# A change to a kernel

A Trainium2 kernel in raw Bass. Each change is traced through the code before it is run; then its result is given, and at the end why.

## The inputs

From the reference program:

~~~python
D_MODEL = 1024
BATCH = 1
SEQ = 512
DEPTH = 2
PLE_DIM = 256
EPS = 1e-6
BLOCK = 128
SB_HEADS = 8
SB_DIM = 64
SB_WIDTH = SB_HEADS * SB_DIM
HG_HEADS = 4
HG_DK = 128
HG_DV = 128
HG_QK = HG_HEADS * HG_DK
HG_V = HG_HEADS * HG_DV
HG_CHUNK = 64
AB_SPLITS = [SB_WIDTH] * 3 + [HG_QK] * 2 + [HG_V] * 2
AB_IN = sum(AB_SPLITS)
AB_OUT = SB_WIDTH + HG_V
SW_HEADS = 16
SW_KV_HEADS = 4
SW_DIM = 64
SW_GROUP = SW_HEADS // SW_KV_HEADS
WINDOW = 128
C_IN = (SW_HEADS + 2 * SW_KV_HEADS) * SW_DIM
C_OUT = SW_HEADS * SW_DIM
N_BUCKETS = 32
MAX_DISTANCE = 128
D_FF = 2816
CONV_W = 3
N_EVEN = (DEPTH + 1) // 2
N_ODD = DEPTH // 2
DEPTH_2 = 1
CHUNK = 64
Q_BLOCK = 128
DIFF_HEADS = 8
DIFF_DH = 64
DIFF_W = DIFF_HEADS * 2 * DIFF_DH
CH_HEADS = 8
CH_DH = 64
CH_W = CH_HEADS * CH_DH
CH_LEFT = 8
REL_CLIP = 128
PEER_HEADS = 8
PEER_NKEYS = 128
PEER_NEXP = PEER_NKEYS * PEER_NKEYS
PEER_DKEY = 128
PEER_TOPK = 16
PEER_BLOCK = 128
IN_COLS = sum(IN_SIZES)
_drawn_inputs = setup_inputs
def setup_inputs(seed=0):
    out = dict(first_inputs(seed))
    for name, value in second_inputs(seed + 1).items():
        if name != "x":
            out[name + "_2"] = value
    return out
def setup_inputs(seed=0):
    import zlib
    import numpy as np
    out = dict(_drawn_inputs(seed))
    spreads = {}
    factors = {'mix_norm': 3.307,
     'hg_out_norm': 5.742,
     'q_norm': 8.0,
     'k_norm': 8.0,
     'sinks': 8.0,
     'ffn_norm': 3.113,
     'ffn_conv_b': 3.078,
     'ple_norm': 8.0,
     'norm1_w_2': 6.333,
     'b_gate_2': 8.0,
     'diff_lq1_2': 8.0,
     'diff_lk1_2': 5.402,
     'diff_lq2_2': 4.599,
     'diff_lk2_2': 3.41,
     'diff_subln_w_2': 8.0,
     'chunk_rel_bias_2': 8.0,
     'norm2_w_2': 8.0,
     'peer_wq_2': 6.434,
     'peer_keys_2': 6.447,
     'peer_u_2': 7.09,
     'peer_v_2': 6.433,
     'final_norm_w_2': 2.782}
    for name, (base, spread) in spreads.items():
        noise = np.random.default_rng([zlib.crc32(name.encode()), seed]).standard_normal(out[name].shape)
        drawn = base * np.exp(spread * noise) if base else spread * noise
        out[name] = __import__('jax').numpy.asarray(drawn.astype(out[name].dtype))
    for name, factor in factors.items():
        out[name] = (out[name] * factor).astype(out[name].dtype)
    return out
~~~

## The kernel

This version passes the check below. Parts that the changes do not touch are left out, as marked.

~~~python
import math
from contextlib import ExitStack, contextmanager
import numpy as np
import concourse.bass as bass
import concourse.mybir as mybir
F32 = mybir.dt.float32
F32R = mybir.dt.float32r
U32 = mybir.dt.uint32
I32 = mybir.dt.int32
ACT = mybir.ActivationFunctionType
ALU = mybir.AluOpType
AX = mybir.AxisListType
P = 128
TOKENS = 512
BLOCKS = TOKENS // P
DENSE_BLOCKS = BLOCKS - 1
DENSE = DENSE_BLOCKS * P
D_MODEL = 1024
D_TILES = D_MODEL // P
EPS = 1e-6
RING = 2
UNROLL = 4
SLOT_TILES = 16
SLOT = SLOT_TILES * P
PIECES = 4
PIECE_TILES = SLOT_TILES // PIECES
PIECE = SLOT // PIECES
SB_HEADS, SB_DIM = 8, 64
HG_HEADS = 4
SW_HEADS, SW_KV = 16, 4
BUCKETS, WINDOW, MAX_DISTANCE = 32, 128, 128
FF_TILES = 2816 // P
CONV = 3
PLE_TILES = 2
DIFF_HEADS = 8
CH_HEADS, REL_CLIP = 8, 128
PEER_HEADS, PEER_KEYS, TOPK = 8, 128, 16
# ... lines 38 to 41 left out
BUCKET_ROWS = 2 * WINDOW + P - 1
# ... lines 43 to 102 left out
def cut(ap, start, size):
    return ap[:, bass.ds(start, size)]
def after(signals):
    return signals + 1
def over_slots(eng, first, count, step):
    rounds = count // UNROLL if count >= 2 * UNROLL else 0
    if rounds:
        with eng.Fori(0, rounds) as r:
            for j in range(UNROLL):
                step(j, r * UNROLL + j, (first + j) % RING, r * (UNROLL // RING) + (first + j) // RING)
    for j in range(UNROLL * rounds, count):
        step(j % UNROLL, j, (first + j) % RING, (first + j) // RING)
# ... lines 115 to 119 left out
def split_product(k, out, left, right, start, stop):
    for n, (a, b) in enumerate(((0, 0), (1, 0), (0, 1))):
# ... lines 122 to 126 left out
class Core:
    def __init__(self, nc, ctx, dram):
        self.nc, self.ctx, self.dram = nc, ctx, dram
        self.period = None
        self.h = self.sbuf("residual", [P, D_TILES * TOKENS])
        self.raw = self.sbuf("weights_raw", [P, RING * SLOT])
        self.ring = ctx.enter_context(nc.sbuf_tensor("weights_split", [P, RING * 2 * SLOT], F32R))
        self.arena = nc.sbuf_base
        assert self.arena % 32 == 0
        self.pointer, self.named = SMALL_AT + 512, 0
        self.consts, self.columns = self.take(CONST_N), self.take(COLUMN_N)
# ... lines 138 to 144 stand in the diff
        self.meetings = self.sem("meetings")
        self.held = self.sem("held")
        self.filled = self.sem("dense_filled")
        self.freed = {"vector": self.sem("dense_freed_vector"), "scalar": self.sem("dense_freed_scalar")}
        self.x_high, self.x_low, self.squared, self.summed, self.inverted = (
            self.sem(s) for s in ("operand_high", "operand_low", "squared", "squares_summed", "norm_inverted"))
        self.fills, self.frees, self.users, self.next_bank = 0, {"vector": 0, "scalar": 0}, {}, 0
        self.counts, self.kept = {}, {}
# ... lines 153 to 158 left out
        before = self.pointer
# ... lines 160 to 171 left out
        before = self.counts.get(name, 0)
        self.counts[name] = before + count
        return before
    def sem(self, name):
        if self.period is None:
            return self.ctx.enter_context(self.nc.semaphore(name))
        self.period_sems.append(self.period.enter_context(self.nc.semaphore(name)))
        return self.period_sems[-1]
    def lasting(self, name):
        if name not in self.kept:
            self.kept[name] = self.ctx.enter_context(self.nc.semaphore(name))
        return self.kept[name]
    def sem_from_one(self, name):
        self.from_one.append(self.sem(name))
        return self.from_one[-1]
    def plan(self, periods):
        stages, before = [], []
        for make in periods:
# ... lines 190 to 192 left out
            made = make()
# ... lines 194 to 201 left out
    def opening(cleared, from_one):
        def tensor(pe):
            for sem in cleared:
                pe.sem_clear(sem)
            for sem in from_one:
                pe.sem_inc(sem, 1)
# ... lines 208 to 230 left out
    def slot_begins(self, pe, place, turn):
        pe.wait_ge(self.weights_ready[place], turn * PIECES + PIECES)
    def piece_begins(self, pe, place, turn, piece):
        pe.wait_ge(self.weights_ready[place], turn * PIECES + piece + 1)
    def release_previous(self, matmul, place):
        matmul.then_inc(self.weights_used[(place - 1) % RING], 1)
class Bank:
    def __init__(self, k, engine, event=None, index=None):
# ... lines 239 to 243 left out
        self.before = k.users.get(index)
# ... lines 245 to 259 left out
        self.memory, self.before, self.free = k.banks[:, index, :], k.users.get(index), free
# ... lines 261 to 297 left out
class Norm:
# ... lines 299 to 301 left out
        self.rstd, self.token_deviation, self.token_rstd = common.rstd, common.token_deviation, common.token_rstd
# ... lines 303 to 311 left out
    def scalar_tile(self, act, n):
        k = self.k
        h = cut(k.h, n * 512, 512)
        k.nc.scalar.activation(self.out.high(n), h, ACT.Copy, scale=k.column(self.gain, n)).then_inc(k.x_high, 1)
# ... lines 316 to 342 left out
    def scalar_root(self, act):
        k = self.k
        self.sum_bank.await_filled(act)
        k.nc.scalar.activation(self.deviation, self.sum_bank.memory, ACT.Sqrt, bias=k.const("eps"),
                               scale=1.0 / D_MODEL).then_inc(k.freed["scalar"], 1)
        if self.by_token:
            self.token_bank.await_filled(act)
            k.nc.scalar.activation(self.token_deviation, self.token_bank.memory[:, 0:BLOCKS], ACT.Sqrt,
                                   bias=k.const("eps"), scale=1.0 / D_MODEL).then_inc(k.freed["scalar"], 1)
    def vector_invert(self, dve):
        k = self.k
        self.sum_bank.await_read(dve)
        k.nc.vector.reciprocal(self.rstd, self.deviation).then_inc(k.inverted, 1)
# ... lines 356 to 362 left out
        self.rstd = k.take(512)
# ... lines 364 to 367 left out
def load_embedding(k, layer, common):
    def scalar(act):
        act.dma_start(common.embedding.rearrange("p (c t) -> p c t", c=PLE_TILES),
                      k.dram["p"][layer]).then_inc(common.embedding_in, 16)
    return Stage(scalar=scalar, meet=False)
def first_norm(k, normed, await_columns, await_input, await_consts):
# ... lines 374 to 379 left out
    def scalar(act):
# ... lines 381 to 384 left out
        for n in range(D_TILES):
            await_input(act, n)
            a.activation(normed.out.high(n), tile(n), ACT.Copy, scale=k.column(normed.gain, n)).then_inc(k.x_high, 1)
# ... lines 388 to 405 left out
def normed_heads(k, normed, tiles, evacuate, parts, width, value_of, meet=False):
    source = normed.out
    first = k.take_tiles(tiles * D_TILES)
    banks = [Bank(k, "vector") for _ in range(2)]
# ... lines 410 to 415 left out
    def tensor(pe):
# ... lines 417 to 421 left out
        for part in range(parts):
            for k0 in range(0, D_TILES, group):
# ... lines 424 to 427 left out
                for b in range(BLOCKS):
                    if k0 == 0:
                        value_banks[part][b].await_free(pe)
# ... lines 431 to 443 left out
    def scalar(act):
        normed.scalar_root(act)
        for part in range(parts):
            for b in range(BLOCKS):
                value_banks[part][b].await_filled(act)
                k.nc.scalar.activation(value_of(part, b), value_banks[part][b].memory[:, 0:width], ACT.Copy,
                                       scale=normed.token_rstd[:, b:b + 1]).then_inc(k.freed["scalar"], 1)
    stage = Stage(tensor, vector, scalar, meet)
    stage.banks, stage.last_value = banks, value_banks[-1][-1]
# ... lines 453 to 455 left out
    banks = [Bank(k, "vector") for _ in range(D_TILES)]
# ... lines 457 to 474 left out
def feed_forward(k, layer, common, normed, after_norm):
# ... lines 476 to 479 left out
    scaled, tapped, convolved, silu_done, multiplied = (
        k.lasting("ffn_" + s) for s in ("scaled", "tapped", "convolved", "silu", "multiplied"))
    pairs_before = layer * FF_TILES
    banks = []
# ... lines 484 to 495 left out
    def vector(dve):
        v = k.nc.vector
        def scale(s):
            for half in range(2):
                bank = banks[s][half]
                bank.await_filled(dve)
                v.tensor_tensor(bank.memory, bank.memory, normed.rstd, ALU.mult).then_inc(scaled, 1)
        def convolve(s):
            for half in range(2):
                y, bank = raw[s % 2][half], banks[s][half].memory
                dve.wait_ge(tapped, 2 * pairs_before + 2 * s + half + 1)
                dve.wait_ge(scaled, 2 * pairs_before + 2 * s + half + 1)
# ... lines 508 to 535 left out
    def scalar(act):
        a = k.nc.scalar
        normed.scalar_root(act)
        def tap(s):
            for half in range(2):
                act.wait_ge(scaled, 2 * pairs_before + 2 * s + half + 1)
                if s >= 2:
                    act.wait_ge(multiplied, pairs_before + s - 1)
                a.activation(raw[s % 2][half], banks[s][half].memory, ACT.Identity,
                             bias=k.column(bias, s + half * FF_TILES),
                             scale=k.column(taps, s + (4 * FF_TILES + half * FF_TILES))).then_inc(tapped, 1)
# ... lines 547 to 549 left out
        def high(s):
            act.wait_ge(multiplied, pairs_before + s + 1)
            a.activation(act_in.high(s), banks[s][1].memory, ACT.Copy).then_inc(k.x_high, 1)
# ... lines 553 to 561 left out
def layer_embedding(k, layer, common, normed, after_norm):
    source = common.embedding
    split = Operand(k, k.take(2 * PLE_TILES * TOKENS, F32R), PLE_TILES)
    scaled, gated, mixed = (k.lasting("ple_" + s) for s in ("scaled", "gated", "mixed"))
    before = layer * D_TILES
# ... lines 567 to 569 left out
    banks = []
# ... lines 571 to 586 left out
    def vector(dve):
        v = k.nc.vector
        for n in range(PLE_TILES):
            dve.wait_ge(k.x_high, split.made_before + n + 1)
# ... lines 591 to 593 left out
        for n in range(D_TILES):
            gate, embedding = banks[n]
            gate.await_filled(dve)
            v.tensor_tensor(gate.memory, gate.memory, normed.rstd, ALU.mult).then_inc(scaled, 1)
# ... lines 598 to 607 left out
    def scalar(act):
        a = k.nc.scalar
        act.wait_ge(common.embedding_in, 16 * (layer + 1))
        for n in range(PLE_TILES):
            a.activation(split.high(n), cut(source, n * 512, 512), ACT.Copy).then_inc(k.x_high, 1)
        normed.scalar_root(act)
        for n in range(D_TILES):
            gate, embedding = banks[n]
            act.wait_ge(scaled, before + n + 1)
# ... lines 617 to 635 left out
        self.bank = Bank(self.k, "vector")
# ... lines 637 to 673 left out
def opening_layer(k, common, hn, after_norm):
# ... lines 675 to 684 left out
    with k.scope(at=X_AT):
        values_b, values_a = units(BLOCKS), units(BLOCKS)
        part, softplus, behind_0, behind_1, odd_queries = (k.take(n) for n in (1280, 1280, 256, 128, 512))
# ... lines 688 to 718 left out
    made = [Bank(k, "vector") for _ in range(3)]
# ... lines 720 to 773 left out
    def split(ap, m):
        v = ap.rearrange("p (n m) -> p n m", m=2 * m)
        return v[:, :, 0:m], v[:, :, m:2 * m]
# ... lines 777 to 1173 left out
    def scalar(act):
# ... lines 1175 to 1231 left out
        def evacuate_values(part, out):
            for b in range(BLOCKS):
                value_banks[part][b].await_filled(act)
                a.activation(out[b], value_banks[part][b].memory, ACT.Copy,
                             scale=normed.token_rstd[:, b:b + 1]).then_inc(k.freed["scalar"], 1)
# ... lines 1237 to 1295 left out
def window_layer(k, common, normed, after_norm):
# ... lines 1297 to 1323 left out
    made, sums, value_banks = [Bank(k, "vector") for _ in range(2)], [], []
# ... lines 1325 to 1491 left out
    def vector(dve):
# ... lines 1493 to 1528 left out
        def invert_half(i, half):
            dve.wait_ge(rooted, i - 1)
            part = cut(deviation, half * 256, 256)
            v.reciprocal(part, part).then_inc(inverted, 1)
        def late_keys(half):
            part = cut(first_deviation[1], half * 256, 256)
# ... lines 1535 to 1589 left out
    def scalar(act):
        a = k.nc.scalar
        def load_table(i):
            act.dma_start(cut(table, 2 * i * BAND, 2 * BAND).rearrange("p (h n) -> p h n", h=2)[:, :, 0:2 * P],
                          skewed(k.dram["window_rows"][2 * i:2 * i + 2], 2, BUCKET_ROWS, 256)).then_inc(table_in[min(i, 2)], 16)
        def opening_square(n):
            made[n].await_read(act)
            a.activation(first_squares[n], first_raw[n], ACT.Square).then_inc(squared, 1)
        def opening_root(n):
            sums[n].await_filled(act)
            a.activation(first_deviation[n], sums[n].memory, ACT.Sqrt, bias=k.const("eps"),
                         scale=1.0 / 64 if n < 2 else 1.0).then_inc(k.freed["scalar"], 1)
        def opening_value(b):
            value_banks[b].await_filled(act)
            a.activation(cut(values, b * 256, 256), value_banks[b].memory[:, 0:256], ACT.Copy,
                         scale=normed.token_rstd[:, b:b + 1]).then_inc(k.freed["scalar"], 1)
        def copy_keys(j):
            for half in range(2):
# ... lines 1608 to 1610 left out
                a.activation(cut(key_pairs[to, :], at, 512), cut(key_pairs[of, :], at, 512), ACT.Copy).then_inc(keys_copied, 1)
# ... lines 1612 to 1615 left out
        def copy(t):
# ... lines 1617 to 1620 left out
            a.activation(halves(turned[t % 3], t), halves(turn_banks[use % 2].memory, t), ACT.Copy).then_inc(copied, 1)
# ... lines 1622 to 1629 left out
        def high(i):
            act.wait_ge(attended, 4 * i + 4)
            a.activation(mixed.high(i), out_banks[i % 2].memory, ACT.Copy).then_inc(k.x_high, 1)
# ... lines 1633 to 1669 left out
def branches(k, common, normed, after_norm):
# ... lines 1671 to 1725 left out
    for t in range(LAST + 1):
# ... lines 1727 to 1730 left out
        if t >= 8 and t % 4 == 0:
            group = t // 4 - 2
            turn_uses[group] = len(turn_free)
            made = out_d.made_before + group + 1 if group < 8 else out_c.made_before + group - 8 + 1
# ... lines 1735 to 1869 left out
    def vector(dve):
# ... lines 1871 to 1894 left out
        def biased_scores(t, f):
# ... lines 1896 to 1900 left out
            v.tensor_tensor_reduce(out=buffer(t, f), in0=score_banks[f].memory[:, 0:(t % 4 + 1) * P], in1=bias_of(t, f),
                                   scale=1.0, scalar=3e38, op0=ALU.add, op1=ALU.min,
# ... lines 1903 to 1913 left out
        def evacuate_dense(n):
            out, scale = dense_place(n)
# ... lines 1916 to 1977 left out
        for n in range(D_TILES):
# ... lines 1979 to 1981 left out
            v.tensor_tensor(gate.memory, gate.memory, common.rstd, ALU.mult).then_inc(scaled_c, 1)
# ... lines 1983 to 2001 left out
    def scalar(act):
        a = k.nc.scalar
        def make_bias(head):
            if head >= 2:
                act.wait_ge(biased, 8 * (head - 1))
            a.activation(bias[head % 2], k.const("distance"), ACT.Copy,
                         scale=cut(k.const("slopes"), head, 1)).then_inc(bias_made, 1)
# ... lines 2009 to 2020 left out
        def copy(t, f):
# ... lines 2022 to 2026 left out
            a.activation(turned[number % 3][:, 0:w], turn_banks[use % 2].memory[:, 0:w], ACT.Copy).then_inc(copied, 1)
# ... lines 2028 to 2034 left out
        def high(group):
            operand, n = (out_d, group) if group < 8 else (out_c, group - 8)
            act.wait_ge(turned_up, turn_uses[group] + 1)
            a.activation(operand.high(n), turn_banks[turn_uses[group] % 2].memory, ACT.Copy,
                         scale=k.column("subln", 0) if group < 8 else 1.0).then_inc(k.x_high, 1)
        def merged_high_tile(n):
            act.wait_ge(merge_made, n + 1)
            a.activation(merged.high(n), last[n][2].memory, ACT.Copy).then_inc(k.x_high, 1)
# ... lines 2043 to 2079 left out
            after_norm.scalar_tile(act, n)
    def whole(pe):
        heads_first.tensor(pe)
        tensor(pe)
    return [Stage(whole, vector, scalar, meet=False)]
def expert_layer(k, common, normed):
    SLOTS, UNITS = PEER_KEYS // 2, 2 * PEER_KEYS
    BATCH, DEPTH, PORTION, GROUP, GROUPS_KEPT = 4, 4, 32, 4, 3
# ... lines 2088 to 2097 stand in the diff
                 (PEER_KEYS + SPARSE_END, 2 * DOTS)]
        if unit <= marks[0][0]:
            return 0
        for (u0, c0), (u1, c1) in zip(marks, marks[1:]):
            if unit <= u1:
                return c0 + (c1 - c0) * (unit - u0) // (u1 - u0)
        return marks[-1][1]
    def share(total, n, count):
# ... lines 2106 to 2122 left out
    with k.scope(at=X_AT):
        staging = [k.take(PEER_KEYS * PORTION) for _ in range(2)]
    with k.scope(at=scratch_at):
        hots = [k.take(2 * BATCH * P) for _ in range(DEPTH)]
        expert_f, expert, share_of, hid, applied = (k.take(P) for _ in range(5))
        result_sums, deviation, rstd, spare = k.take(2 * BLOCKS), k.take(2 * BLOCKS), k.take(BLOCKS), k.take(8)
# ... lines 2129 to 2143 left out
    with k.scope(at=HN_AT):
        gain_row, results = k.take(D_MODEL), [k.take(D_MODEL) for _ in range(2)]
# ... lines 2146 to 2155 left out
    APPLIED = LATE + list(range(len(gathered) - 4, len(gathered)))
# ... lines 2157 to 2164 left out
        half = cut(hn.memory, side * D_TILES * TOKENS, D_TILES * TOKENS)
# ... lines 2166 to 2180 left out
    uses, before = [], []
    for i, home in enumerate(homes):
        uses.append(homes[:i + 1].count(home))
        before.append(max([j for j in range(i) if homes[j] == home], default=None))
    (keys_in, normalised, scored, copied, order, exp_in, exp_out, chosen_ready, turned_up, emptied, activated, hot,
     weighted, made, matrix_copied, iota_placed, multiplied, high_made, ready, used, out_filled, gain_in, result_summed,
     result_sized, result_rooted, result_inverted, result_made, unit_begun, unit_high, residual_turned, residual_kept,
     tokens_turned, indexed, eaten, weighed, applied_made, scaled) = (k.lasting("experts_" + s) for s in (
         "keys_in", "normalised", "scored", "scores_copied", "order", "to_exp", "exped", "chosen", "turned", "emptied",
         "activated", "hot", "weighted", "made", "matrix_copied", "iota_placed", "multiplied", "high_made", "ready",
# ... lines 2191 to 2196 stand in the diff
    results_out = [k.lasting(f"experts_results_out_{n}") for n in range(2)]
    row_in = [k.lasting(f"experts_row_in_{n}") for n in range(len(gathered))]
    query_first = k.take_tiles(8 * D_TILES)
    query_banks = []
    for n in range(D_TILES):
        query_banks.append(Bank(k, "vector"))
        if n == 1:
            normed.reserve_sums()
# ... lines 2205 to 2211 left out
    hidden_banks = [Bank(k, None, (activated, n + 1), index=3 + n % 3) for n in range(PEER_KEYS)]
    token_banks = [Held(k, 6 + n, (eaten, DOTS)) for n in range(2)]
    tokens = k.banks[:, 6:8, :].rearrange("p b n -> p (b n)")
    out_banks = [Held(k, n, None) for n in range(2 * DENSE_BLOCKS)]
    matrix_after = {n: list(share(batches, n - MATRIX_FIRST, MATRIX_COUNT))
                    for n in range(MATRIX_FIRST, MATRIX_FIRST + MATRIX_COUNT)}
    def unit_place(unit):
        slot = first_slot + unit // 2
        return slot % RING, slot // RING
    def by_vector(unit):
        return unit >= PEER_KEYS and unit % 2 == 1
    def halves(unit):
        place, half = unit_place(unit)[0], unit % 2 * D_MODEL
        raw = cut(k.raw, place * SLOT + half, D_MODEL)
        high = cut(k.ring, place * 2 * SLOT + half, D_MODEL)
        low = cut(k.ring, (place * 2 + 1) * SLOT + half, D_MODEL)
        return raw, high, low
    def unit_begins(pe, unit):
        place, turn = unit_place(unit)
        pe.wait_ge(k.weights_ready[place], turn * PIECES + (unit % 2 + 1) * PIECES // 2)
# ... lines 2232 to 2239 left out
        place, j = group % GROUPS_KEPT, keys_of(group)
# ... lines 2241 to 2244 left out
        place, j, c = group % GROUPS_KEPT, keys_of(group), portions - 1
# ... lines 2246 to 2248 left out
        place, slot = group % GROUPS_KEPT, keys_of(group) // 2
# ... lines 2250 to 2252 left out
    def first_groups(sp, slot):
        if slot == first_slot + SLOTS:
            sp.wait_ge(stored[0], 16 * (portions // 2))
            sp.wait_ge(stored[1], 16 * (portions // 2 - 1))
            load_gates(sp, 0, portions - 1)
            sp.wait_ge(matrix_copied, batches)
            load_last_portion(sp, 0)
        if slot == first_slot + SLOTS + 1:
            load_gates(sp, 1, portions - 1)
            load_last_portion(sp, 1)
            for p in range(2):
                sp.wait_ge(hidden_written[p], 16)
            load_hidden(sp, 1)
        if slot == first_slot + SLOTS + 3:
            sp.wait_ge(stored[1], 16 * (portions // 2))
            for place in range(2):
                sp.wait_ge(group_in[place], first_loads[place])
            load_gates(sp, 2, portions)
            for p in range(2):
                sp.wait_ge(hidden_written[p], 32)
            load_hidden(sp, 2)
        at = slot - first_slot - SLOTS
        if at >= 4 and at % 2 == 0 and at // 2 + 1 < PEER_KEYS // GROUP:
            group = at // 2 + 1
            sp.wait_ge(multiplied, GROUP * (group - GROUPS_KEPT + 1))
            if group == GROUPS_KEPT:
                sp.wait_ge(group_in[1], first_loads[1])
            load_gates(sp, group, portions)
            for p in range(2):
                sp.wait_ge(hidden_written[p], 16 * ((PEER_KEYS - GROUP) // 4))
# ... lines 2283 to 2285 left out
    def tensor(pe):
# ... lines 2287 to 2340 left out
        def matrix(g):
            if by_scalar(g):
                pe.wait_ge(scaled, BATCH * sum(by_scalar(n) for n in range(g + 1)))
# ... lines 2344 to 2347 left out
            else:
                pe.wait_ge(emptied, 3 * DENSE_BLOCKS)
# ... lines 2350 to 2353 left out
            last.then_inc(made, 1)
# ... lines 2355 to 2400 left out
        for b in range(DENSE_BLOCKS):
            for half in range(2):
# ... lines 2403 to 2406 left out
                last.then_inc(out_filled, 1)
    def sparse(dve, i):
# ... lines 2409 to 2417 left out
        else:
            if j == 0:
                dve.wait_ge(weighed, 1)
# ... lines 2421 to 2425 left out
    def vector(dve):
# ... lines 2427 to 2511 left out
        def one_hot(g):
            if g >= DEPTH:
                dve.wait_ge(made, g - DEPTH + 1)
# ... lines 2515 to 2546 left out
        def value_low(unit):
            raw, high, low = halves(unit)
            place, turn = unit_place(unit)
            dve.wait_ge(k.weights_ready[place], turn * PIECES + PIECES // 2)
            dve.wait_ge(unit_high, unit + 1)
            v.tensor_tensor(low, raw, high.bitcast(F32), ALU.subtract).then_inc(k.weights_ready[place], PIECES // 2)
        normed.vector_invert(dve)
        for n in range(D_TILES):
            query_banks[n].await_filled(dve)
            v.tensor_tensor(queries.rearrange("p (b h t) -> p h b t", b=BLOCKS, h=PEER_HEADS)[:, n],
                            by_block(query_banks[n].memory), by_block(common.rstd), ALU.mult).then_inc(k.freed["vector"], 1)
# ... lines 2558 to 2564 left out
        dve.wait_ge(emptied, 3 * DENSE_BLOCKS)
        dve.wait_ge(iota_placed, 2)
        for g in range(batches):
            one_hot(g)
            consume(len(share(IN_MATRIX, g, batches)))
            if not by_scalar(g):
                weigh_rows(g)
        consume(BEFORE_GATES)
        for e in range(PEER_KEYS):
            gate(e)
            if e:
                gated_low(e - 1)
                if by_vector(PEER_KEYS + e - 1):
                    value_low(PEER_KEYS + e - 1)
            consume(max(0, planned(PEER_KEYS + e + 1) - sparse_done[0]))
        gated_low(PEER_KEYS - 1)
        if by_vector(UNITS - 1):
# ... lines 2582 to 2594 stand in the diff
                v.scalar_tensor_tensor(out=results[n % 2][:, half * 512:(half + 1) * 512],
                                       in0=k.banks[:, 2 * b + half, :], scalar=rstd[:, n:n + 1],
                                       in1=gain_row[:, half * 512:(half + 1) * 512], op0=ALU.mult,
                                       op1=ALU.mult).then_inc(result_made, 1)
    def scalar(act):
        a = k.nc.scalar
        def unit_split(unit):
            place, turn = unit_place(unit)
            raw, high, _ = halves(unit)
            act.wait_ge(k.raw_in[place], 16 * turn + 16)
            if unit < 2 * RING:
                act.wait_ge(k.weights_used[place], turn + 1)
            else:
                act.wait_ge(unit_begun, unit - 2 * RING + 1)
            a.activation(high, raw, ACT.Copy).then_inc(unit_high, 1)
        def copy_scores(r, s):
# ... lines 2611 to 2613 left out
            for n in range(2):
                a.activation(scores[0][:, (2 * s + n) * 512:(2 * s + n + 1) * 512], score_banks[n].memory,
                             ACT.Copy).then_inc(copied, 1)
        def keep_residual():
            act.wait_ge(residual_turned, 1)
            act.wait_ge(k.x_low, hn.made_before + D_TILES)
            for n in range(2):
                a.activation(residual[:, n * 512:(n + 1) * 512], token_banks[n].memory, ACT.Copy).then_inc(residual_kept, 1)
        def activate(n):
# ... lines 2623 to 2628 left out
            if n % 2 and n < PEER_KEYS - GROUP:
                act.wait_ge(activated, n + 1)
                act.dma_start(k.dram["hidden"][n // 2], buffer).then_inc(hidden_written[n // 2 % 2], 16)
        def empty_choices(r):
            b = ORDER[r]
            act.wait_ge(turned_up, r)
            for n in range(3):
                a.activation(cut(turned, n * DENSE + b * P, P), score_banks[0].memory[:, n * P:(n + 1) * P],
                             ACT.Copy).then_inc(emptied, 1)
        def copy_matrix(g):
# ... lines 2639 to 2642 left out
            act.wait_ge(made, g + 1)
            at = g % per_portion * BATCH
            a.activation(by_key[:, :, at:at + BATCH],
                         score_banks[g % 2].memory.rearrange("p (n t) -> p n t", t=BATCH),
                         ACT.Copy).then_inc(matrix_copied, 1)
            if g % per_portion == per_portion - 1:
                act.wait_ge(matrix_copied, g + 1)
                act.dma_start(k.dram["routing"][portion].rearrange("p j t -> p (j t)"),
                              staging[portion % 2]).then_inc(stored[portion % 2], 16)
        def scale_rows(g):
            act.wait_ge(hot, g + 1)
            for t in range(BATCH):
                row = cut(hots[g % DEPTH], t * P, P)
                a.activation(row, row, ACT.Copy, scale=cut(turned, 2 * DENSE + g * BATCH + t, 1)).then_inc(scaled, 1)
        act.dma_start(key_table, k.dram["peer_keys"]).then_inc(keys_in, 16)
        normed.scalar_root(act)
        for n in range(D_TILES):
            act.wait_ge(normalised, n + 1)
            a.activation(hn_tile(0, n), by_block(common.work[n % 2]), ACT.Copy).then_inc(k.x_high, 1)
            if n == 5:
                unit_split(0)
                unit_split(1)
# ... lines 2665 to 2667 left out
        unit_split(2)
        unit_split(3)
        for n in range(PEER_KEYS):
            for r in range(1, BLOCKS):
                if n in (SCORE_AT[r], SCORE_AT[r] + 1):
                    copy_scores(r, n - SCORE_AT[r])
                if n == TURN_AT[r]:
                    empty_choices(r)
                    if r == BLOCKS - 1:
                        a.activation(iota, k.const("iota"), ACT.Copy).then_inc(iota_placed, 1)
                        act.wait_ge(emptied, 3 * DENSE_BLOCKS)
                        a.activation(shares, cut(turned, 2 * DENSE, DENSE), ACT.Copy).then_inc(iota_placed, 1)
            for r in range(BLOCKS):
                if n == EXP_AT[r]:
                    act.wait_ge(exp_in, r + 1)
                    a.activation(exped_s, shifted, ACT.Exp).then_inc(exp_out, 1)
# ... lines 2684 to 2690 stand in the diff
                    scale_rows(g)
        for p in range(2):
            act.wait_ge(hidden_written[p], 16 * ((PEER_KEYS - GROUP) // 4))
        for e in range(PEER_KEYS):
            if e == 0:
                act.wait_ge(eaten, max(i for i in range(DOTS) if homes[i] in ASKED[len(ALWAYS):]) + 1)
            if e == 2:
                act.wait_ge(eaten, DOTS)
                a.activation(applied, hid, ACT.Gelu).then_inc(weighed, 1)
            if e == SPARSE_END:
                act.wait_ge(eaten, max(i for i in range(2 * DOTS) if homes[i] > LATE[-1]) + 1)
                act.dma_start(gain_row, k.dram["final_row"]).then_inc(gain_in, 16)
            act.wait_ge(multiplied, e + 1)
# ... lines 2704 to 2713 stand in the diff
                else:
                    act.wait_ge(out_filled, 2 * b + half + 1)
                a.activation(squares[half], k.banks[:, 2 * b + half, :], ACT.Square,
                             accum_out=result_sums[:, 2 * n + half:2 * n + half + 1]).then_inc(result_summed, 1)
            act.wait_ge(result_sized, n + 1)
            a.activation(deviation[:, BLOCKS + n:BLOCKS + n + 1], deviation[:, n:n + 1], ACT.Sqrt, bias=k.const("eps"),
# ... lines 2720 to 2730 stand in the diff
        issued = [0]
        def fetch(i):
            home = homes[i]
            if i == 0:
                pool.wait_ge(indexed, 1)
            if uses[i] == 1:
                if home == 2 or home in ASKED[len(ALWAYS):]:
                    pool.wait_ge(scored, 2 if home == 2 else 2 * (home - len(ALWAYS)) + 4)
# ... lines 2739 to 2744 left out
            table = k.dram["peer_u"] if i < DOTS else k.dram["peer_v"]
# ... lines 2746 to 2749 left out
        def make_low(unit, n):
            raw, high, low = halves(unit)
            k.nc.gpsimd.tensor_tensor(cut(low, n * PIECE, PIECE), cut(raw, n * PIECE, PIECE),
                                      cut(high, n * PIECE, PIECE).bitcast(F32),
                                      ALU.subtract).then_inc(k.weights_ready[unit_place(unit)[0]], 1)
        for unit in range(UNITS):
            if not by_vector(unit):
                pool.wait_ge(unit_high, unit + 1)
                k.hold(pool)
                for n in range(PIECES // 2):
                    make_low(unit, n)
            if unit < PEER_KEYS:
                ahead = 4 if unit < 32 else 5 if unit < 54 else 6
                goal = planned(unit - 3) + ahead if unit > 20 else 0
            else:
                goal = min(2 * DOTS, planned(unit) + 8)
            if unit < PEER_KEYS + 3:
# ... lines 2767 to 2778 left out
def load_inputs(k):
# ... lines 2780 to 2784 left out
    def load_part(eng, n):
        at, count = PARTS[n]
        eng.dma_start(cut(k.h, at * 512, count * 512), cut(k.dram["x"], at * 512, count * 512)).then_inc(x_in[n], 16)
    def load(act):
        act.dma_start(cut(k.columns, gain_at, gain_width), cut(k.dram["columns"], gain_at, gain_width)).then_inc(gain_in, 16)
        load_part(act, 0)
    def load_constants(sp):
        sp.dma_start(cut(k.columns, rest, COLUMN_N - rest), cut(k.dram["columns"], rest, COLUMN_N - rest)).then_inc(columns_in, 16)
        sp.dma_start(k.consts[:, :], k.dram["consts"]).then_inc(consts_in, 16)
    def await_columns(act):
        act.wait_ge(gain_in, 16)
    def await_tile(act, n):
        for part, (at, _) in enumerate(PARTS):
            if at == n:
                act.wait_ge(x_in[part], 16)
# ... lines 2800 to 2802 left out
    k.load_part, k.load_constants = load_part, load_constants
    return load, await_columns, await_tile, await_consts
def program(nc, dram):
    ctx = ExitStack()
    with ctx:
        k = Core(nc, ctx, dram)
# ... lines 2809 to 2828 left out
        def run(eng, which):
            met = 0
            for stage in stages:
                part = {"tensor": stage.tensor, "vector": stage.vector, "scalar": stage.scalar}[which]
                if part:
                    part(eng)
# ... lines 2835 to 2838 left out
        block = ctx.enter_context(nc.Block())
        @block.sync
        def _(sp):
            def load(place, slot, turn):
                if turn is not None:
                    sp.wait_ge(k.weights_ready[place], turn * PIECES)
                sp.dma_start(k.raw[:, place * SLOT:(place + 1) * SLOT],
                             dram["weights"][bass.ds(slot, 1)].rearrange("s p n -> (s p) n")
# ... lines 2847 to 2856 stand in the diff
            k.load_late(sp)
            values_first = k.hidden_first + PEER_KEYS // 2
            with sp.Fori(1, values_first // RING) as turn:
                for place in range(RING):
                    load(place, turn * RING + place, turn)
# ... lines 2862 to 2876 stand in the diff
                def make_high(n):
                    k.nc.gpsimd.tensor_scalar(cut(high, n * PIECE, PIECE), cut(raw, n * PIECE, PIECE), 1.0, 1.0,
                                              ALU.mult, ALU.mult).then_inc(k.high_made, 1)
                def make_low(n):
                    pool.wait_ge(k.high_made, turn * (RING * PIECES) + (place * PIECES + n + 1))
# ... lines 2882 to 2896 stand in the diff
            k.expert_pool(pool)
        @block.tensor
        def _(pe):
            for place in range(RING - 1):
                pe.sem_inc(k.weights_used[place], 1)
            run(pe, "tensor")
        @block.vector
        def _(dve):
# ... lines 2905 to 2920 left out
        both = [feature(w, t).reshape(D_TILES, t, P, P) for w, t in ((gate, D_TILES), (mix, PLE_TILES))]
        return np.concatenate(both, axis=1).reshape(-1, P, P)
# ... lines 2923 to 2987 left out
def build(nc, shapes):
    dram = {n: nc.dram_tensor(f"in_{n}", s, F32, kind="ExternalInput").ap() for n, s in shapes.items()}
    dram["out"] = nc.dram_tensor("out_0", (TOKENS, D_MODEL), F32, kind="ExternalOutput").ap()
    dram["window_rows"] = nc.dram_tensor("window_rows", (SW_HEADS, P, BUCKET_ROWS), F32).ap()
    dram["chunk_rows"] = nc.dram_tensor("chunk_rows", (CH_HEADS, P, TOKENS + P - 1), F32).ap()
    dram["hidden"] = nc.dram_tensor("hidden", (PEER_KEYS // 2, P, 2 * DENSE), F32).ap()
    dram["routing"] = nc.dram_tensor("routing", (DENSE // 32, P, PEER_KEYS, 32), F32).ap()
# ... lines 2995 to 3004 left out
~~~

## The check

Each version is built for the chip and then run in the instruction-level simulator with its race detector on. The run must end, and the outputs must be finite and agree with the reference within bounds. A version can fail by a data race, a semaphore race, a deadlock, NaN or inf, wrong values, a read of memory that it has not written, or a refusal by the build. The simulator fills memory that was never written with NaN and refuses most reads of bytes that still belong to an earlier tile.

## Change 1, to the kernel above

~~~diff
--- before.py
+++ after.py
@@ -138,7 +138,7 @@
         assert self.arena + self.pointer <= nc.sbuf_usable_end
         self.banks = ctx.enter_context(nc.psum_tensor("banks", [P, 8, 512], F32))
         self.raw_in = [self.sem(f"weights_raw_in_{i}") for i in range(RING)]
-        self.first_piece_in = self.sem("weights_first_piece_in")
+        self.piece_in = [self.sem(f"weights_piece_in_{n}") for n in range(2)]
         self.high_made = self.sem("weights_high_made")
         self.weights_ready = [self.sem(f"weights_split_{i}") for i in range(RING)]
         self.weights_used = [self.sem(f"weights_used_{i}") for i in range(RING)]
@@ -2088,10 +2088,11 @@
     batches, per_portion, portions = DENSE // BATCH, PORTION // BATCH, DENSE // PORTION
     lists = 2 * PEER_HEADS
     ORDER = [DENSE_BLOCKS] + list(range(DENSE_BLOCKS))
+    RESULT_ORDER = [DENSE_BLOCKS] + list(range(DENSE_BLOCKS))
     DOTS = P
     SCORE_AT, EXP_AT, TURN_AT = [0, 8, 27, 50], [15, 38, 60, 82], [None, 45, 67, 88]
     MATRIX_FIRST, MATRIX_COUNT = 89, 34
-    IN_ROUTE, IN_MATRIX, BEFORE_GATES = [0, 22, 22, 22], 50, 8
+    IN_ROUTE, IN_MATRIX, BEFORE_GATES = [0, 22, 22, 22], 50, 12
     SPARSE_END = 123
     def planned(unit):
         marks = [(19, 0), (42, 22), (64, 44), (86, 66), (122, 116), (PEER_KEYS, DOTS - 4), (PEER_KEYS + 2, DOTS), (PEER_KEYS + 3, DOTS),
@@ -2191,6 +2192,8 @@
          "used", "out_filled", "gain_in", "result_summed", "result_sized", "result_rooted", "result_inverted",
          "result_made", "unit_begun", "unit_high", "residual_turned", "residual_kept", "tokens_turned", "indexed",
          "sparse_eaten", "weighed", "applied_made", "scaled"))
+    last_weighed, last_made, last_scaled, last_half_out = (
+        k.lasting("experts_last_" + s) for s in ("weighed", "made", "scaled", "half_out"))
     hidden_written = [k.lasting(f"experts_hidden_written_{n}") for n in range(2)]
     stored = [k.lasting(f"experts_stored_{n}") for n in range(2)]
     group_in = [k.lasting(f"experts_group_in_{n}") for n in range(GROUPS_KEPT)]
@@ -2582,13 +2585,23 @@
             value_low(UNITS - 1)
         consume(2 * DOTS - sparse_done[0])
         dve.wait_ge(gain_in, 16)
-        for n, b in enumerate(ORDER):
+        for n, b in enumerate(RESULT_ORDER):
+            if n == BLOCKS - 1:
+                dve.wait_ge(results_out[n % 2], 16)
+                dve.wait_ge(result_summed, 2 * n + 1)
+                v.tensor_tensor(results[n % 2][:, 0:512], k.banks[:, 2 * b, :], gain_row[:, 0:512],
+                                ALU.mult).then_inc(last_weighed, 1)
             dve.wait_ge(result_summed, 2 * n + 2)
             v.tensor_tensor(deviation[:, n:n + 1], result_sums[:, 2 * n:2 * n + 1], result_sums[:, 2 * n + 1:2 * n + 2],
                             ALU.add).then_inc(result_sized, 1)
             dve.wait_ge(result_rooted, n + 1)
             v.reciprocal(rstd[:, n:n + 1], deviation[:, BLOCKS + n:BLOCKS + n + 1]).then_inc(result_inverted, 1)
             dve.wait_ge(result_inverted, n + 1)
+            if n == BLOCKS - 1:
+                v.scalar_tensor_tensor(out=results[n % 2][:, 512:1024], in0=k.banks[:, 2 * b + 1, :],
+                                       scalar=rstd[:, n:n + 1], in1=gain_row[:, 512:1024], op0=ALU.mult,
+                                       op1=ALU.mult).then_inc(last_made, 1)
+                continue
             if n >= 2:
                 dve.wait_ge(results_out[n % 2], 16)
             for half in range(2):
@@ -2684,7 +2697,7 @@
             activate(n)
             for g in matrix_after.get(n, ()):
                 copy_matrix(g)
-            if n + 2 * RING < PEER_KEYS + 3:
+            if n + 2 * RING < PEER_KEYS + 2:
                 unit_split(n + 2 * RING)
             for g in matrix_after.get(n + 1, ()):
                 if by_scalar(g):
@@ -2704,10 +2717,12 @@
             if e >= 4:
                 act.wait_ge(used, e - 3)
             a.activation(operand_high(e % 4), gated[e % 2], ACT.Copy).then_inc(high_made, 1)
+            if e == 1:
+                unit_split(PEER_KEYS + 2)
             if e >= 3:
                 unit_split(PEER_KEYS + e)
         a.activation(spare[:, 0:1], k.const("eps"), ACT.Sqrt)
-        for n, b in enumerate(ORDER):
+        for n, b in enumerate(RESULT_ORDER):
             for half in range(2):
                 if n == 0:
                     act.wait_ge(eaten, 2 * DOTS)
@@ -2720,11 +2735,25 @@
                          scale=1.0 / D_MODEL).then_inc(result_rooted, 1)
             if n:
                 send(act, n - 1)
-        send(act, BLOCKS - 1)
-        for p in range(2):
-            act.wait_ge(results_out[p], 16 * (BLOCKS // 2))
+        n = BLOCKS - 1
+        half = cut(results[n % 2], 0, 512)
+        act.wait_ge(last_weighed, 1)
+        act.wait_ge(result_inverted, n + 1)
+        a.activation(half, half, ACT.Copy, scale=rstd[:, n:n + 1]).then_inc(last_scaled, 1)
+        act.wait_ge(last_scaled, 1)
+        act.dma_start(last_rows(0), half).then_inc(results_out[n % 2], 16)
+        act.wait_ge(results_out[0], 16 * (BLOCKS // 2))
+        act.wait_ge(results_out[1], 16 * (BLOCKS // 2))
+    def last_rows(half):
+        b = RESULT_ORDER[BLOCKS - 1]
+        return k.dram["out"][b * P:(b + 1) * P, half * 512:(half + 1) * 512]
+    def send_last_half(sp):
+        sp.wait_ge(last_made, 1)
+        sp.dma_start(last_rows(1), cut(results[(BLOCKS - 1) % 2], 512, 512)).then_inc(last_half_out, 16)
+        sp.wait_ge(last_half_out, 16)
+    k.send_last_half = send_last_half
     def send(act, n):
-        b = ORDER[n]
+        b = RESULT_ORDER[n]
         act.wait_ge(result_made, 2 * n + 2)
         act.dma_start(k.dram["out"][b * P:(b + 1) * P, :], results[n % 2]).then_inc(results_out[n % 2], 16)
     def pool_part(pool):
@@ -2847,10 +2876,12 @@
                              ).then_inc(k.raw_in[place], 16)
             def load_columns(start, stop, signal):
                 sp.dma_start(k.raw[:, start:stop], dram["weights"][0][:, start:stop]).then_inc(signal, 16)
-            load_columns(0, PIECE, k.first_piece_in)
+            load_columns(0, PIECE, k.piece_in[0])
             k.load_part(sp, 1)
-            load_columns(PIECE, SLOT, k.raw_in[0])
-            for part in range(2, 5):
+            load_columns(PIECE, 2 * PIECE, k.piece_in[1])
+            k.load_part(sp, 2)
+            load_columns(2 * PIECE, SLOT, k.raw_in[0])
+            for part in range(3, 5):
                 k.load_part(sp, part)
             load(1, 1, None)
             k.load_constants(sp)
@@ -2862,15 +2893,14 @@
             for slot in range(values_first, k.slots):
                 load(slot % RING, slot, slot // RING)
                 k.after_load(sp, slot)
+            k.send_last_half(sp)
         @block.gpsimd
         def _(pool):
-            def split(place, turn, in_two=False):
+            def split(place, turn, by_piece=False):
                 raw = k.raw[:, place * SLOT:(place + 1) * SLOT]
                 high = k.ring[:, place * 2 * SLOT:place * 2 * SLOT + SLOT]
                 low = k.ring[:, place * 2 * SLOT + SLOT:(place + 1) * 2 * SLOT]
-                if in_two:
-                    pool.wait_ge(k.first_piece_in, 16)
-                else:
+                if not by_piece:
                     pool.wait_ge(k.raw_in[place], turn * 16 + 16)
                 pool.wait_ge(k.weights_used[place], turn + 1)
                 k.hold(pool)
@@ -2882,15 +2912,21 @@
                     k.nc.gpsimd.tensor_tensor(cut(low, n * PIECE, PIECE), cut(raw, n * PIECE, PIECE),
                                               cut(high, n * PIECE, PIECE).bitcast(F32),
                                               ALU.subtract).then_inc(k.weights_ready[place], 1)
-                make_high(0)
-                if in_two:
+                ahead = 0
+                if by_piece:
+                    for n in range(2):
+                        pool.wait_ge(k.piece_in[n], 16)
+                        make_high(n)
+                        make_low(n)
                     pool.wait_ge(k.raw_in[place], 16)
-                for n in range(1, PIECES):
+                    ahead = 2
+                make_high(ahead)
+                for n in range(ahead + 1, PIECES):
                     make_high(n)
                     make_low(n - 1)
                 make_low(PIECES - 1)
             for place in range(RING):
-                split(place, 0, in_two=place == 0)
+                split(place, 0, by_piece=place == 0)
             with pool.Fori(1, k.hidden_first // RING) as turn:
                 for place in range(RING):
                     split(place, turn)
~~~

### Trace

1. Hunks in order.
- Core: `first_piece_in` becomes the list `piece_in` of two semaphores.
- Expert constants: `RESULT_ORDER` is added, equal to `ORDER`, i.e. [3,0,1,2]. `BEFORE_GATES` goes from 8 to 12.
- Four lasting semaphores are added: `last_weighed`, `last_made`, `last_scaled`, `last_half_out`.
- Vector tail: for n=3 the row block is made in two halves of `results[1]`, from banks 4 and 5.
- Scalar: unit 130's split moves from hidden trip n=126 to value trip e=1.
- Scalar tail: the first half is scaled in place and sent by ACT; SP sends the second half.
- SP start: slot 0 is loaded in three DMAs, with x part 2 issued earlier.
- Pool start: slot 0 is split by pieces.

2. Slot 0 loads. Columns 0:512 raise `piece_in[0]`, 512:1024 raise `piece_in[1]`, and 1024:2048 raise `raw_in[0]`. Together they cover 2048 columns once. `raw_in[0]` still gets 16 in turn 0, so `turn * 16 + 16` holds later. x parts 1, 2, 3, 4 are each issued once by SP, and part 0 by ACT. Each DMA has its own semaphore, so no partial counts mix.

3. Pool split of place 0, turn 0. For n=0 it waits `piece_in[0]`, makes high (`high_made` 1), then `make_low(0)` waits 1. For n=1, high gives 2 and low waits 2. Then `raw_in[0]` 16, `ahead = 2`, `make_high(2)` gives 3. The loop runs n=3 only: high gives 4, `make_low(2)` waits 3, and the last `make_low(3)` waits 4. That is four highs and four lows, so `weights_ready[0]` is 4. Place 1 with `ahead = 0` runs high 0, then n=1..3, as before: `high_made` 8 at the end. A Fori trip with turn=1 starts its waits at 9. Counts agree.

4. Can SP overwrite `raw` place 0 too soon? The next load does `sp.wait_ge(k.weights_ready[place], turn * PIECES)`, i.e. 4. The fourth low follows all three load waits on Pool, and every low waited for its high. The reuse is ordered after all three DMAs.
`k.hold(pool)` now runs before the piece wait instead of after it. Its body is left out. SP's loads are issued without any wait on Pool, so the piece waits end in any case.

5. `BEFORE_GATES = 12`. Vector totals: routes 22*3=66, matrix 50 gives 116, plus 12 gives 128 = `DOTS`; before, it was 124. Are rows 124..127 fetched without needing a gate? Pool at unit 127 has goal `planned(124)+6` = 118+6 = 124. So rows 124..127 come at unit 128, whose goal is `planned(128)+8` = 132. Pool there needs `unit_high` 129, from `unit_split(128)` at n=124. That split stays within `n + 2*RING < 130`. It needs `unit_begun` 125, which is hidden-phase work on PE. No gate is needed in the printed lines; some of `fetch` is left out.

6. Do later counts survive? After e=0, `planned(129)` is 126, so `max(0, 126-128)` is 0. After e=1 and e=2 the goal is 128, again 0. After e=3 `planned(132)` may exceed 128, and `sparse` for j==0 waits `weighed` 1. ACT gives this at e=2 after `eaten` ≥ 128, already true, and `multiplied` 2 from gate(1). There is no loop. The final `consume(2 * DOTS - sparse_done[0])` still ends at 256.

7. Unit 130. Hidden trips now split up to n=125, unit 129; e=1 splits 130; e=3 splits 131; e=127 splits 255. The order of `unit_high` is unbroken, so `unit + 1` still names the unit. ACT reaches the split after `multiplied` ≥ 2.
Does gate(0) or gate(1) need anything from unit 130? Pool stops at unit 130 for `unit_high` 131, having fetched to at most `planned(129)+8` = 134. Vector needs only 128 rows by then. Vector's `value_low(129)` at e=2 needs `unit_high` 130, given at n=125. `value_low(131)` at e=4 needs 132, given at ACT e=3 after gate(3), and Pool's two increments for unit 130.

8. SP in the same stretch. Slot 65 (units 130, 131) waits only for slot 63's splits. After it come groups 0 and 1 of gates, with `matrix_copied` complete by hidden trip 122. Slot 66 waits for units 128 and 129 (e=2), slot 67 for 130 and 131 (e=4). Group 2 is first used at gate(8), so group 1 already carries gates 4..7. PE wants unit 130 only for e=2. The move delays work but makes no cycle. Waits inside `unit_split` (`raw_in`, `unit_begun` 127) moved along with it, so the overwrite of the high half remains guarded.

9. Tail at n=3, b=2. Vector waits `results_out[1]` 16. ACT issues `send(act, 1)` in its own trip n=2, needing `result_made` 4, already due; so this ends. Then `result_summed` ≥ 7 means ACT's Square of bank 4 is complete. Vector reads bank 4 while ACT squares bank 5. The Trainium skill's PSUM page names collisions per bank and quadrant, so separate banks are clean. PE's last write to bank 4 is covered through `out_filled` 5. Bank 5 is read by Vector after `result_summed` 8, with ACT off it. Each product has a single PSUM input, and the outputs are fp32 SBUF.

10. `continue` skips the `if n >= 2` wait; the same wait stands at the top of that trip and covers both halves of `results[1]`. `result_made` ends at 6; `send(act, 2)` wants exactly 6.

11. ACT's half. It waits `last_weighed` 1 and `result_inverted` 4, scales columns 0:512 in place by `rstd[:, 3]`, then waits `last_scaled` 1 before the DMA. Completion of data and scalar is thus waited on. `results_out[1]` reaches 32 and `results_out[0]` 32, matching `16 * (BLOCKS // 2)`. The second increment of `results_out[1]` comes after Vector's wait for 16, through `last_weighed`. The value is (x·gain)·rstd instead of (x·rstd)·gain, a rounding difference only.

12. SP's half. `last_made` 1 follows the write of columns 512:1024; the DMA reads only these and writes `out` columns 512:1024 of rows 256:384. ACT's DMA writes columns 0:512. They are disjoint, and SP waits 16 before ending. `last_rows` is defined when `scalar` runs, as the stage is made first. Reusing the names `half` and `n` in `scalar` comes after its loops; the printed helpers take their own parameters.

13. Space: no SBUF is added. Semaphores grow by five; the total cannot be formed from the printed lines.

14. Weighing. No fault followed. The riskiest new accesses are ACT's in-place scaling of `results[1]`, closed by `act.wait_ge(last_weighed, 1)` with `result_inverted`, and Vector's early read of bank 4, closed by `result_summed` ≥ 7. Remaining risk lies in unseen fetch waits for rows 124..127 and in the semaphore total. The forecast is a pass.

Verdict before the run: it passes the check (chance of passing: 86 in 100).

### Result

The version passed the check. It also gave the right result on a Trainium2 chip.

## Why change 1 passed

A near version failed with a data race:

~~~text
PsumBankConflict: PSUM bank conflict (core 0): DVE READ(banks) and the earlier Activation READ(banks) both use PSUM bank 4, partitions 0-31, and nothing orders them: the earlier instruction is Activation instruction #1903 and engine DVE is only synchronized with Activation instructions through #1901.
Prior Instruction I-28816 : ACT Activation wait:S[experts_out_filled]>=5 out=[dt.float32@memory_202_250_set:[[512, 128], [1, 512]], dt.float32@memory_174_222_set+6:[[8, 128], [1, 1]]] in=[dt.float32@banks_set+2048:[[4096, 128], [1, 512]], 0, 1, 0] func=ActivationFunctionType.Square  update:S[experts_result_summed]++1
[cut]
~~~

From that version to this one:

~~~diff
--- before.py
+++ after.py
@@ -2589,8 +2589,7 @@
             if n == BLOCKS - 1:
                 dve.wait_ge(results_out[n % 2], 16)
-                for half in range(2):
-                    dve.wait_ge(out_filled, 2 * b + half + 1)
-                    v.tensor_tensor(results[n % 2][:, half * 512:(half + 1) * 512], k.banks[:, 2 * b + half, :],
-                                    gain_row[:, half * 512:(half + 1) * 512], ALU.mult).then_inc(last_weighed, 1)
+                dve.wait_ge(result_summed, 2 * n + 1)
+                v.tensor_tensor(results[n % 2][:, 0:512], k.banks[:, 2 * b, :], gain_row[:, 0:512],
+                                ALU.mult).then_inc(last_weighed, 1)
             dve.wait_ge(result_summed, 2 * n + 2)
             v.tensor_tensor(deviation[:, n:n + 1], result_sums[:, 2 * n:2 * n + 1], result_sums[:, 2 * n + 1:2 * n + 2],
@@ -2600,7 +2599,7 @@
             dve.wait_ge(result_inverted, n + 1)
             if n == BLOCKS - 1:
-                dve.wait_ge(last_weighed, 2)
-                half = cut(results[n % 2], 512, 512)
-                v.tensor_scalar(half, half, rstd[:, n:n + 1], None, ALU.mult).then_inc(last_made, 1)
+                v.scalar_tensor_tensor(out=results[n % 2][:, 512:1024], in0=k.banks[:, 2 * b + 1, :],
+                                       scalar=rstd[:, n:n + 1], in1=gain_row[:, 512:1024], op0=ALU.mult,
+                                       op1=ALU.mult).then_inc(last_made, 1)
                 continue
             if n >= 2:
~~~

The easiest place to break is Vector's early work in the last result trip (n=3, b=2). It reads PSUM bank 4 while ACT is still squaring that block's banks. `dve.wait_ge(result_summed, 2 * n + 1)`, value 7, lets that read start only after ACT's Square of bank 4 has completed. ACT may then be on bank 5. The bank 5 product comes after `result_summed` 8 and after the `result_inverted` wait.

The near version waited only for `out_filled`, 5 for bank 4. ACT's Square waits for the same value, so PE's finish released both readers and nothing ordered one against the other. The message names that pair: DVE READ against ACT #1903, `wait:S[experts_out_filled]>=5`, bank 4, with DVE synchronized only through #1901. Its loop's bank 5 read likely had the same gap; the message does not name it. This version drops both early `out_filled` reads.

The deciding rule is in the Trainium skill's PSUM page and in the message: two engines on one bank and quadrant need an order, even read against read. The page reports wrong data from such colliding reads on trn2. The near version's chip run is not run; this version gave the right result on a chip.

The trace in hindsight. The forecast was right. Step 9 decided it: 2*3+1 = 7 puts Vector's bank 4 read behind ACT's Square, and bank 5 waits for 8.

Step 8 is false in "After it come groups 0 and 1 of gates". The branch `slot == first_slot + SLOTS` loads group 0 at relative slot 64, before slot 65; only group 1 follows slot 65. So "waits only for slot 63's splits" is false too: SP in program order first passes group 0's waits, `stored` and `matrix_copied` 96 among them. The last copy falls in trip 122 (89+34-1), so the no-cycle finding stands.

Open doubts settled by the passing run: the unseen `fetch` waits for rows 124..127, the moved `k.hold(pool)`, whose body is left out, and the five extra semaphores.

To carry over. When a change lets Vector read earlier a PSUM bank that ACT also reads, check that one of the two waits for the other's completed read of that bank, not merely for the matmul that filled it, since read against read in one bank and quadrant also conflicts.
